# A change to a kernel

A Trainium2 kernel in Tile. Each change is traced through the code before it is run; then its result is given, and at the end why.

## The inputs

From the reference program:

~~~python
D_MODEL = 1024
BATCH = 1
SEQ = 256
DEPTH = 2
GRID_W = 64
Q_BLOCK = 128
HEAD_DIM = 64
ROPE_THETA = 10000.0
EPS = 1e-6
NEG_INF = -1e30
A_HEADS = 8
A_KV_HEADS = 2
B_HEADS = 8
B_BRANCHES = ((128, 1), (512, 4), (2048, 16))
NUM_BUCKETS = 32
REL_MAX_DISTANCE = 1024
C_HEADS = 16
C_Q_RANK = 256
C_KV_RANK = 128
C_NOPE_DIM = 64
C_ROPE_DIM = 32
C_V_DIM = 64
D_FF = 4 * D_MODEL
A_Q_W = A_HEADS * HEAD_DIM
A_KV_W = A_KV_HEADS * HEAD_DIM
B_W = B_HEADS * HEAD_DIM
AB_IN_W = A_Q_W + 2 * A_KV_W + 3 * B_W
AB_OUT_IN = A_Q_W + B_W
C_DOWN_W = C_Q_RANK + C_KV_RANK + C_ROPE_DIM
C_QK_DIM = C_NOPE_DIM + C_ROPE_DIM
C_OUT_IN = C_HEADS * C_V_DIM
N_EVEN = (DEPTH + 1) // 2
N_ODD = DEPTH // 2
N_EVEN_2 = (DEPTH + 1) // 2
N_ODD_2 = DEPTH // 2
MIX_WIDTH = D_MODEL
HALF = MIX_WIDTH // 2
ML_HEADS = 4
ML_HD = HALF // ML_HEADS
ML_CHUNK = 64
FOX_HEADS = 8
FOX_HD = HALF // FOX_HEADS
FOX_QBLOCK = 128
SSM_HEADDIM = 64
SSM_HEADS = HALF // SSM_HEADDIM
SSM_GROUPS = 2
SSM_CONV = 4
def setup_inputs(seed=0):
    out = dict(first_inputs(seed))
    for name, value in second_inputs(seed + 1).items():
        if name != "x":
            out[name + "_2"] = value
    return out
def setup_inputs(seed=0):
    import zlib
    import numpy as np
    out = dict(_drawn_inputs(seed))
    spreads = {}
    factors = {'norm_mix_g': 7.033,
     'a_q_norm_g': 8.0,
     'a_k_norm_g': 8.0,
     'c_q_norm_g': 8.0,
     'c_kv_norm_g': 8.0,
     'ev_ml_norm_2': 8.0,
     'od_conv_b_2': 8.0,
     'od_d_skip_2': 8.0,
     'od_ssm_norm_2': 8.0,
     'od_pool_b_2': 8.0,
     'od_pool_scale_2': 3.003,
     'ffn_conv_b_2': 6.512}
    for name, (base, spread) in spreads.items():
        noise = np.random.default_rng([zlib.crc32(name.encode()), seed]).standard_normal(out[name].shape)
        drawn = base * np.exp(spread * noise) if base else spread * noise
        out[name] = __import__('jax').numpy.asarray(drawn.astype(out[name].dtype))
    for name, factor in factors.items():
        out[name] = (out[name] * factor).astype(out[name].dtype)
    return out
~~~

## The kernel

This version passes the check below. Parts that the changes do not touch are left out, as marked.

~~~python
import math
from contextlib import ExitStack
import numpy as np
import concourse.bass as bass
import concourse.tile as tile
from concourse import mybir
from concourse._compat import with_exitstack
F32 = mybir.dt.float32
F32R = mybir.dt.float32r
AF = mybir.ActivationFunctionType
ALU = mybir.AluOpType
AX = mybir.AxisListType
P = 128
S = 256
D = 1024
KT = D // P
# ... lines 17 to 19 left out
RAWS = 3
PIECE = 2048
SUB = 512
# ... lines 23 to 28 stand in the diff
N_FF1 = 4096
N_FF2 = 2816
def _cols(*spans):
    return np.concatenate([np.arange(a, b) for a, b in spans])
def _mla_q_cols(pair):
    out = []
    for h in (2 * pair, 2 * pair + 1):
        b = h * 96
        nope = np.arange(b, b + 64)
        x1 = np.arange(b + 64, b + 80)
        x2 = np.arange(b + 80, b + 96)
        rope = [x1, x2, x2, x1]
        out += [nope, *rope] if h % 2 == 0 else [*rope, nope]
    return np.concatenate(out)
def weight_plan():
    plan = []
    def xs(name, idx, cols, kts=range(KT), nk=4):
        kts = list(kts)
        for i in range(0, len(kts), nk):
            plan.append((name, idx, kts[i:i + nk], cols))
    def ws(name, idx, cols, kts=range(KT), w=256):
        for i in range(0, len(cols), w):
            plan.append((name, idx, list(kts), cols[i:i + w]))
    def down(name, idx, kts, lo=0):
        for i in range(0, len(kts), 2):
            plan.append((name, idx, kts[i:i + 2], np.arange(D)))
    def mlp(idx):
        up = lambda i: ws("mlp_w1", idx, np.arange(256 * i, 256 * i + 256))
        xs("mlp_w1", idx, np.arange(512))
# ... lines 58 to 63 left out
    def ffn(idx):
        cc = lambda t: _cols((128 * t, 128 * t + 128), (N_FF2 + 128 * t, N_FF2 + 128 * t + 128))
        xs("ffn_w_up_2", idx, np.concatenate([cc(0), cc(1)]))
        for i in range(1, 11):
            ws("ffn_w_up_2", idx, cc(2 * i))
            ws("ffn_w_up_2", idx, cc(2 * i + 1))
            if 2 <= i < 10:
# ... lines 71 to 77 stand in the diff
        ws("ab_w_in", 0, np.arange(768 + 256 * i, 1024 + 256 * i))
        ws("ab_w_in", 0, np.arange(1280 + 256 * i, 1536 + 256 * i))
    down("ab_w_out", 0, list(range(8)))
    mlp(0)
    xs("c_w_down", 0, np.arange(256, 416), nk=8)
    xs("c_w_down", 0, np.arange(256), nk=8)
    ukv = np.arange(2048).reshape(16, 128)
    plan.append(("c_w_ukv", 0, [0], ukv[:, 64:].ravel()))
    for q, d in ((0, None), (1, 0), (2, 1), (3, 2), (None, 3)):
        if q is not None:
            plan.append(("c_w_uq|c_w_ukv", 0, [q], None))
        if d is not None:
            down("c_w_out", 0, [2 * d, 2 * d + 1])
    mlp(1)
    xs("ev_w_in_2", 0, np.arange(1024, 1536))
    ws("ev_w_in_2", 0, np.concatenate([_cols((2052, 2056), (3592, 3600)), np.full(20, 2052), _cols((2048, 2052)), np.full(28, 2048)]))
    ws("ev_w_in_2", 0, np.arange(512, 1024))
    ws("ev_w_in_2", 0, np.arange(0, 512))
    xs("ev_w_in_2", 0, np.arange(1536, 2048))
    xs("ev_w_in_2", 0, np.arange(2056, 2568))
    xs("ev_w_in_2", 0, np.arange(2568, 3080))
    xs("ev_w_in_2", 0, np.arange(3080, 3592))
    down("ev_w_out_2", 0, list(range(8)))
    ffn(0)
    xs("od_w_in_2", 0, np.arange(1544, 2056))
    ws("od_w_in_2", 0, np.concatenate([np.arange(1536, 1544), np.full(56, 1536)]))
    ws("od_w_in_2", 0, np.arange(1024, 1536))
    ws("od_w_in_2", 0, np.arange(512, 1024))
    xs("od_w_in_2", 0, np.arange(0, 512))
# ... lines 107 to 109 left out
def lay_weights(inputs):
    parts, sizes = [], []
    src = {}
# ... lines 113 to 135 left out
def shape_tables():
# ... lines 137 to 154 left out
    off = np.arange(-255, 256)
# ... lines 156 to 196 left out
        self.tiles, self.rings = {}, {}
        for i, name in enumerate(self.ENGINES):
            setattr(self, name, Engine(self, getattr(nc, name), name, i))
    def tile(self, ap):
        key = ap.tensor.name
        if key not in self.tiles:
            tag = getattr(ap.tensor, "tag", None)
            n = math.prod(ap.tensor.shape[1:]) // GRAIN + 1
            new = self.tiles[key] = Tracked(n)
            if tag is not None:
                ring = self.rings.setdefault(tag, [])
                meta = ap.tensor.tag_meta
                if meta is not None and meta.bufs and len(ring) >= meta.bufs:
                    new.read[:] = self.last(ring[-meta.bufs])
                ring.append(new)
        return self.tiles[key]
# ... lines 213 to 221 left out
        at = np.array([ap.offset % ap.ap[0][0] if ap.ap[0][0] else ap.offset])
# ... lines 223 to 282 left out
class Kern:
# ... lines 284 to 287 left out
        self.const = pool("const", 1)
        self.wraw = pool("wraw", RAWS)
# ... lines 290 to 306 left out
        self.off = np.concatenate([[0], np.cumsum([P * n for n in sizes])]).tolist()
        self.raw, self.w = {}, {}
# ... lines 309 to 314 left out
        self.ratio = 0.0
# ... lines 316 to 324 left out
    def scr(self, shape):
        return self.scrp.tile(shape, F32, tag="s4", name="s4", bufs=3)
    def scr2(self, shape):
        return self.scrp.tile(shape, F32, tag="s2", name="s2", bufs=5)
    def tiny(self, n):
        return self.tn.tile([P, n], F32, tag="tiny", name="tiny")
    def bcast(self, out, name, off, n):
        src = self.a[name]
        self.nc.sync.dma_start(out=out, in_=bass.AP(tensor=src.tensor, offset=src.offset + off, ap=[[0, P], [1, n]]))
    def dmas(self, ahead=RAWS):
        while self.n_dma < min(self.n_split + ahead, len(self.sizes)):
            i, n = self.n_dma, self.sizes[self.n_dma]
            t = self.wraw.tile([P, PIECE], F32, tag="raw", name="raw")
            self.nc.sync.dma_start(
                out=t[:, :n], in_=self.a["weights"][self.off[i]:self.off[i + 1]].rearrange("(p n) -> p n", p=P)
            )
            self.raw[i] = t
            self.n_dma += 1
    def split_step(self):
        i = self.n_split
        n = self.sizes[i]
        if self.part == 0:
            hi = self.wsp.tile([P, PIECE], F32R, tag="hi", name="hi")
            lo = self.wsp.tile([P, PIECE], F32R, tag="lo", name="lo")
            self.w[i] = (hi, lo)
        hi, lo = self.w[i]
        raw = self.raw[i]
# ... lines 352 to 362 left out
    def piece(self, name, nk):
# ... lines 364 to 369 left out
        hi, lo = self.w[i]
# ... lines 371 to 416 left out
    def mark(self, name, *more):
        self.marks[name] = self.done(*more)
# ... lines 419 to 425 left out
    def defer(self, fn, *more):
        self.n_defer += 1
        self.deferred.append((self.done(*more), self.n_defer, fn))
    def need(self, *marks):
        for mark in marks:
            while mark not in self.marks:
                self.splits()
                t = min(self.deferred)[0] if self.deferred else math.inf
                times = [e[1] for e in self.bg if isinstance(e[1], (int, float))]
                times += [self.marks[e[1]] for e in self.bg if not isinstance(e[1], (int, float)) and e[1] in self.marks]
                u = min(times, default=math.inf)
                assert min(t, u) < math.inf, mark
                if t <= u:
                    self.defer_step()
                else:
                    self.bg_step(True)
# ... lines 442 to 454 left out
    def split_from(self, hi, lo, src):
        self.nc.scalar.activation(out=hi, in_=src, func=AF.Copy)
        self.nc.vector.tensor_tensor(out=lo, in0=src, in1=hi.bitcast(F32), op=ALU.subtract)
    def xt_tile(self):
        t = self.xp.tile([P, 2, KT, S], F32R, tag="xt", name="xt")
        return t
    def unit_x(self, w, xt, ncols, npieces, post, mid=None, kind="acc"):
        nk = KT // npieces
        pieces = []
        for h in range(2):
            acc = self.ps([P, 512], kind)
            t = slice(h * P, h * P + P)
            for j in range(npieces):
                if h == 0:
# ... lines 469 to 475 stand in the diff
                            self.hold = False
                        xh = xt[:, 0, kt, t]
# ... lines 478 to 484 stand in the diff
                if h == 1:
                    self.free(pieces[j])
            post(h, acc)
    def unit_w(self, w, xt, post, kind="acc", nkt=KT):
# ... lines 489 to 491 left out
        for j in range(2):
            for kt in range(nkt):
                self.mm3w(acc[:, j], xt[:, 0, kt], xt[:, 1, kt], wh[:, kt, j * P:j * P + P],
                          wl[:, kt, j * P:j * P + P], kt == 0, kt == nkt - 1)
# ... lines 496 to 498 left out
    def unit_gates(self, w, xt, post):
        pc = self.piece(w, KT)
        acc = self.ps([P, S], "acc")
        for kt in range(KT):
            self.mm3w(acc[:64], xt[:, 0, kt], xt[:, 1, kt], pc[1][:, kt], pc[2][:, kt], kt == 0, kt == KT - 1)
# ... lines 504 to 506 left out
        self.nc.scalar.activation(out=t, in_=acc[:64], func=AF.Copy)
# ... lines 508 to 512 left out
        self.defer(go)
    def down_piece(self, acc, pc, x, h, start, stop, cs=(0, 1)):
        _, wh, wl = pc
        for c in cs:
            for k in range(2):
                xh, xl = x(k)
                t = slice(h * P, h * P + P)
# ... lines 520 to 522 left out
    def down_last(self, acc, w, xs, post, mid, needs=None, start=False):
        n = len(xs)
        pcs = []
        for i in range(n):
            if needs:
                self.need(*needs(i))
            pcs.append(self.piece(w, 2))
            for c in range(2):
                self.down_piece(acc, pcs[i], xs[i], 0, start and i == 0, i == n - 1, (c,))
# ... lines 532 to 537 left out
        for c in range(2):
            for i in range(n):
                if c == 1 and i == n - 1:
                    mid()
                self.down_piece(acc, pcs[i], xs[i], 1, start and i == 0, i == n - 1, (c,))
            post(1, c, acc[1][c])
        self.free(*pcs)
    def rstd(self, ss, scale, eps):
        nc = self.nc
        n = ss.shape[-1]
        sd, rs = self.tiny(n), self.tiny(n)
        nc.scalar.activation(out=sd, in_=ss, func=AF.Sqrt, scale=scale, bias=self.eps[:, eps:eps + 1])
        nc.vector.reciprocal(out=rs, in_=sd)
        return rs
    def gain(self, name, off):
# ... lines 553 to 574 stand in the diff
        nc.vector.bn_aggr(out=mv, in_=st)
        sd, rs = self.tiny(1), self.tiny(1)
        nc.scalar.activation(out=sd, in_=mv[:, 1:2], func=AF.Sqrt, bias=self.eps[:, 1:2])
        for c in range(2):
            sl = slice(c * 512, c * 512 + 512)
            nc.vector.scalar_tensor_tensor(out=res[:, h, sl], in0=res[:, h, sl], scalar=mv[:, 0:1], in1=g[:, sl],
                                           op0=ALU.subtract, op1=ALU.mult)
        nc.vector.reciprocal(out=rs, in_=sd)
        for c in range(2):
            sl = slice(c * 512, c * 512 + 512)
# ... lines 585 to 598 stand in the diff
        hT = self.xp.tile([P, 4, 2, 2, S], F32R, tag="xt", name="hT")
        load()
        if gated:
# ... lines 602 to 606 left out
        def up_mlp(u, p):
# ... lines 608 to 611 left out
            hi = hT[:, u % 4, 0].rearrange("p a b -> p (a b)")
            lo = hT[:, u % 4, 1].rearrange("p a b -> p (a b)")
            self.split_from(hi, lo, q)
        def up_ffn(u, p):
            c = [self.lay.tile([P, S], F32, tag=f"c{g}", name=f"c{g}", bufs=2) for g in range(2)]
            for g in (1, 0):
                w = cw[:, u, g]
                nc.scalar.activation(out=c[g], in_=p[:, g], func=AF.Identity, scale=w[:, 2:3], bias=w[:, 3:4])
            for s in (1, 2):
                for g in (1, 0):
                    w = cw[:, u, g]
                    nc.vector.scalar_tensor_tensor(out=c[g][:, s:], in0=p[:, g, :S - s], scalar=w[:, 2 - s:3 - s],
                                                   in1=c[g][:, s:], op0=ALU.mult, op1=ALU.add)
# ... lines 625 to 629 left out
            self.split_from(hT[:, s, 0, k], hT[:, s, 1, k], q)
        up = up_ffn if gated else up_mlp
        slot = (lambda u: u // 2) if gated else (lambda u: u)
# ... lines 633 to 639 left out
        self.unit_x(up_w, xt, 512, 2, post0, part_b, kind="s")
# ... lines 641 to 673 left out
    def exp_rows(self, p, src, nb, hh, n, scale=1.0):
# ... lines 675 to 679 left out
    def attend(self, npairs, logits, v, out, name, prep=None, add=None, causal=False, when=None,
# ... lines 681 to 700 left out
        def stage_t(i, h):
            if h == 0:
                pt[i] = self.scr([P, 2, 2, S])
            nk = 1 if causal and h == 0 else 2
# ... lines 705 to 709 left out
            dst = pt[i][:, :, 0:nk, h * P:h * P + P]
# ... lines 711 to 714 left out
        def stage_o(i):
# ... lines 716 to 726 left out
            hi, lo = out(i)
# ... lines 728 to 733 left out
        while o < npairs:
            c = []
            bank = self.clock.free("s", 3)
            if t > 2 * o + 1 and (after is None or after in self.marks):
# ... lines 738 to 742 left out
            if s < n2 and s - t < N_P and (prep is None or q > i) and (key is None or key in self.marks):
                free = bank if self.any_kind() == "s" else self.clock.free("acc", 4)
                c.append((max(at_s.get(i, 0.0), self.marks.get(key, 0.0), free), 2))
            if prep and q < npairs and s >= 2 * q - 2:
                c.append((bank, 3))
            if not c:
                yield after if key is None or key in self.marks else key
                continue
            ok = [e for e in c if e[0] <= self.now]
            if not ok and not forced:
                forced = True
                yield min(c)[0]
                continue
# ... lines 756 to 767 left out
                s += 1
            else:
                prep(q)
# ... lines 771 to 794 stand in the diff
        box = {}
        def load():
            if box:
                return
            box["g"] = self.gain(f"{which}_g_2", layer * D)
            box["b"] = self.gain(f"{which}_b_2", layer * D)
        st = [self.tiny(12), self.tiny(12)]
        def store(h, c):
            if last:
                sl = slice(c * 512, c * 512 + 512)
                nc.sync.dma_start(out=self.a["out"][h * P:h * P + P, sl], in_=self.res[:, h, sl])
        def post(h, c, acc):
            sl = slice(c * 512, c * 512 + 512)
            nc.vector.scalar_tensor_tensor(out=self.res[:, h, sl], in0=self.res[:, h, sl], scalar=ALPHA, in1=acc,
                                           op0=ALU.mult, op1=ALU.add)
            nc.vector.bn_stats(out=st[h][:, 6 * c:6 * c + 6], in_=self.res[:, h, sl])
            if c == 1:
                self.ln_part(h, box["g"], box["b"], st[h], lambda c: store(h, c))
        def mid():
            if not last:
                box["xt"] = self.xt_tile()
                self.tr_half(self.res[:, 0], box["xt"], 0)
        def part_b():
            self.tr_half(self.res[:, 1], box["xt"], 1)
        return load, post, mid, part_b, box
    def project(self, w, oT, order, needs, close):
        load, post, mid, part_b, box = close
        self.closing = True
        acc = [[self.ps([P, 512], "acc") for _ in range(2)] for _ in range(2)]
        x = lambda d: (lambda k: (oT[:, 0, order[d] * 2 + k], oT[:, 1, order[d] * 2 + k]))
        self.need(*needs(order[0]))
        pc = self.piece(w, 2)
        for h in range(2):
            self.down_piece(acc, pc, x(0), h, True, False)
        self.free(pc)
        def last(i):
            if i == 2:
                self.need(*needs(order[3]))
            return needs(order[i + 1])
        load()
        self.down_last(acc, w, [x(1), x(2), x(3)], post, mid, last)
        assert not self.bg and not self.deferred
        self.closing = False
        return part_b, box
    def finish(self, stage):
        if self.stop == stage:
            for h in range(2):
                self.nc.sync.dma_start(out=self.a["out"][h * P:h * P + P, :], in_=self.res[:, h])
            return True
        return False
    def run(self):
        nc, a = self.nc, self.a
        self.res = self.big.tile([P, 2, D], F32, name="res")
        self.ident = self.const.tile([P, P], F32, name="ident")
        self.eps = self.const.tile([P, 2], F32, name="eps")
# ... lines 850 to 866 stand in the diff
            return
        part_b, box = close[3:]
        with self.tc.tile_pool(name="l1", bufs=1) as self.lay:
# ... lines 870 to 876 stand in the diff
            return
        part_b, box = close[3:]
        with self.tc.tile_pool(name="l2", bufs=1) as self.lay:
            part_b, box = self.layer2(box["xt"], part_b)
        if self.finish("mix2"):
            return
        close = self.close_ln("ln2", 0)
        with self.tc.tile_pool(name="f2", bufs=1) as self.lay:
            self.ffn(box["xt"], part_b, True, 0, *close[:3])
        if self.finish("ffn0"):
            return
        part_b, box = close[3:]
        with self.tc.tile_pool(name="l3", bufs=1) as self.lay:
            part_b, box = self.layer3(box["xt"], part_b)
        if self.finish("mix3"):
            return
# ... lines 893 to 908 stand in the diff
            self.bcast(gq[:, i, 0], nm, 0, 64)
            self.bcast(gq[:, i, 1, 0:32], nm, 32, 32)
            self.bcast(gq[:, i, 1, 32:64], nm, 0, 32)
        rb, tmp = L([32, 8], "rb"), L([32, 3, 512], "vb")
        oh, lnc, f8 = tmp[:, 0], tmp[:8, 1], tmp[:8, 2]
        nc.sync.dma_start(out=rb, in_=a["rel_bias"])
# ... lines 915 to 918 left out
        def biases():
            p = self.ps([8, 512])
            self.mm(p, rb, oh)
            nc.vector.tensor_tensor(out=f8, in0=p, in1=lnc, op=ALU.add)
            nc.sync.dma_start(out=fd, in_=f8)
            nc.sync.dma_start(out=gd[:, :].rearrange("h (p j) -> h p j", p=P),
                              in_=fd[:, :].unsqueeze(1).to_broadcast([8, P, 512]))
# ... lines 926 to 932 left out
        va = L([P, 2, 2, 192], "va")
        nc.gpsimd.memset(va, 0.0)
        qbT = L([P, 4, S], "qT", bufs=2)
# ... lines 936 to 942 stand in the diff
            nc.scalar.activation(out=sq, in_=src, func=AF.Square)
            bc = lambda x: x.unsqueeze(1).to_broadcast([P, n, x.shape[-1]])
            nc.vector.tensor_reduce(out=ss, in_=sq, axis=AX.X, op=ALU.add)
            rs = self.rstd(ss, 1.0 / 64, 0)
            nc.vector.tensor_tensor(out=t1, in0=src, in1=bc(tab[:, i, 0, h]), op=ALU.mult)
            nc.vector.tensor_tensor(out=t2[:, :, 0:32], in0=src[:, :, 32:64], in1=bc(tab[:, i, 1, h, 0:32]), op=ALU.mult)
            nc.vector.tensor_tensor(out=t2[:, :, 32:64], in0=src[:, :, 0:32], in1=bc(tab[:, i, 1, h, 32:64]), op=ALU.mult)
            if scale != 1.0:
                nc.vector.tensor_scalar(out=rs, in0=rs, scalar1=scale, scalar2=None, op0=ALU.mult)
            nc.vector.tensor_tensor(out=t1, in0=t1, in1=t2, op=ALU.add)
            return t1, rs, t2
        def post_q(h, acc):
            t1, rs, t2 = normed_rope(acc.rearrange("p (n d) -> p n d", d=64), 0, h, 8, 0.125)
            nc.vector.tensor_tensor(out=t2, in0=t1, in1=rs.unsqueeze(2).to_broadcast([P, 8, 64]), op=ALU.mult)
            def go():
                p = self.ps([P, 4, P])
                f = t2.rearrange("p n d -> p (n d)")
# ... lines 960 to 965 stand in the diff
            kk = self.scr2([P, 2, 256])
            kv = kk.rearrange("p g (e d) -> p g e d", d=64)
            nc.gpsimd.memset(kv[:, :, 1:3], 0.0)
            for e in (0, 3):
                nc.vector.tensor_tensor(out=kv[:, :, e], in0=t1, in1=rs.unsqueeze(2).to_broadcast([P, 2, 64]), op=ALU.mult)
            vv = va[:, h].rearrange("p g (e d) -> p g e d", d=64)
            for e in (0, 2):
                nc.scalar.activation(out=vv[:, :, e], in_=acc[:, 128:256].rearrange("p (g d) -> p g d", d=64), func=AF.Copy)
            def go():
                p = self.ps([P, 2, 2, P])
                for g in range(2):
                    for e in range(2):
                        self.tr(p[:, g, e], kk[:, g, e * P:e * P + P])
                nc.vector.tensor_copy(out=kaT[:, :, :, h * P:h * P + P], in_=p)
# ... lines 980 to 991 stand in the diff
            nc.sync.dma_start(out=t, in_=bass.AP(tensor=g.tensor, offset=g.offset + 127, ap=[[511, P], [P * 512, 2], [1, 384]]))
            ft[i] = t
        def logits(i, h, p):
            for j in range(2):
                if i < 4:
                    self.mm(p[:, j], qaT[:, i, h * P:h * P + P], kaT[:, i // 2, j])
                else:
# ... lines 999 to 1006 stand in the diff
            return va[:, k, i // 2, 64 * j:64 * j + P] if i < 4 else vb[:, k, i - 4, 64 * j:64 * j + P]
        for i in range(3):
# ... lines 1009 to 1015 stand in the diff
        self.unit_x(("ab_w_in", 0), xt, 512, 2, post_v)
        def post_q2(p, i):
            nc.scalar.activation(out=qbT[:, 2 * i:2 * i + 2], in_=p, func=AF.Copy, scale=0.125)
        def post_k2(p, i):
            nc.scalar.activation(out=kbT[0:64, 2 * i:2 * i + 2, 0], in_=p[0:64], func=AF.Copy)
            nc.vector.tensor_copy(out=kbT[64:128, 2 * i:2 * i + 2, 1], in_=p[64:128])
            self.mark(("qk", i))
# ... lines 1023 to 1029 stand in the diff
        gqk = L([P, 384], "gqk")
        self.bcast(gqk[:, 0:256], "c_q_norm_g", 0, 256)
        self.bcast(gqk[:, 256:384], "c_kv_norm_g", 0, 128)
# ... lines 1033 to 1042 left out
        def post_kv(h, acc):
            ss = self.tiny(1)
            junk = self.scr2([P, 128])
            nc.scalar.activation(out=junk, in_=acc[:, 0:128], func=AF.Square, accum_out=ss)
            rs = self.rstd(ss, 1.0 / 128, 0)
# ... lines 1048 to 1053 left out
            nc.vector.scalar_tensor_tensor(out=t[:, 0:128], in0=acc[:, 0:128], scalar=rs, in1=gqk[:, 256:384],
                                           op0=ALU.mult, op1=ALU.mult)
            bc = lambda x: x.unsqueeze(1).to_broadcast([P, 4, 32])
            nc.vector.tensor_tensor(out=t[:, 128:256].rearrange("p (r d) -> p r d", d=32), in0=bc(t1), in1=bc(t2), op=ALU.add)
            def go():
# ... lines 1059 to 1061 left out
                tt = slice(h * P, h * P + P)
# ... lines 1063 to 1070 left out
        def post_q(h, acc):
            ss = self.tiny(1)
            junk = self.scr2([P, 256])
            nc.scalar.activation(out=junk, in_=acc[:, 0:256], func=AF.Square, accum_out=ss)
            rs = self.rstd(ss, 1.0 / 256, 0)
# ... lines 1076 to 1087 left out
        def values(h, pc):
            _, wh, wl = pc
            t = slice(h * P, h * P + P)
            for c in range(2):
                acc = self.ps([P, 512], "acc")
                sl = slice(c * 512, c * 512 + 512)
                self.mm3x(acc, cT[:, 0, 2, t], cT[:, 1, 2, t], wh[:, 0, sl], wl[:, 0, sl], True, True)
                vv = v[:, h, 4 * c:4 * c + 4].rearrange("p g (e d) -> p g e d", d=64)
                nc.scalar.activation(out=vv[:, :, 0:3:2], in_=acc.rearrange("p (g e d) -> p g e d", g=4, e=2), func=AF.Copy)
                self.tick()
        self.unit_x(("c_w_down", 0), xt, 160, 1, post_kv, part_b)
        self.unit_x(("c_w_down", 0), xt, 256, 1, post_q)
        oT = self.xt_tile()
        self.need("q")
        qT = {}
        wq = {}
        def prep(i):
# ... lines 1105 to 1112 left out
            nc.scalar.activation(out=kT[0:64, b, 0], in_=pk[0:64], func=AF.Copy)
# ... lines 1114 to 1121 left out
            nc.vector.tensor_tensor(out=t, in0=pq, in1=rq, op=ALU.mult)
        def logits(i, h, p):
            for j in range(2):
# ... lines 1125 to 1139 stand in the diff
        e, z, z2, q = T("e"), T("z"), T("z2"), T("q")
        gp = nc.gpsimd
        nc.scalar.activation(out=e, in_=x, func=AF.Abs)
        nc.scalar.activation(out=e, in_=e, func=AF.Exp, scale=-1.0)
        nc.vector.tensor_scalar(out=z, in0=e, scalar1=2.0, scalar2=None, op0=ALU.add)
# ... lines 1145 to 1147 left out
        gp.tensor_scalar(out=q, in0=z2, scalar1=1.0 / 17, scalar2=1.0 / 15, op0=ALU.mult, op1=ALU.add)
        for n in (13, 11, 9, 7, 5, 3, 1):
            gp.tensor_tensor(out=q, in0=q, in1=z2, op=ALU.mult)
            gp.tensor_scalar(out=q, in0=q, scalar1=1.0 / n, scalar2=None, op0=ALU.add)
# ... lines 1152 to 1154 left out
    def layer2(self, xt, part_b):
        nc, a, lay = self.nc, self.a, self.lay
        L = lambda shape, name, **k: lay.tile(shape, F32, tag=name, name=name, **k)
        def rows(*src):
            t = self.gb.tile([P, D], F32, tag="g", name="g")
            for i, (nm, off, n) in enumerate(src):
                self.bcast(t[:, i * 512:i * 512 + n], nm, off, n)
# ... lines 1162 to 1184 left out
        gk = L([P, 2, 3, 12], "gk")
# ... lines 1186 to 1222 left out
        def post_qk(p, i, kq):
            for j in range(2):
                n = 2 * i + j
                nc.scalar.activation(out=qk[:, 4 * kq + n], in_=p[:, j], func=AF.Identity, scale=sc if kq else 1.0,
                                     bias=bq[:, n:n + 1] if kq else bch[:, 4 + n:5 + n])
# ... lines 1228 to 1235 left out
        oT = self.xt_tile()
        def mlstm():
# ... lines 1238 to 1254 left out
            def two(n):
# ... lines 1256 to 1264 left out
                dst = hml[:, :, n * P:n * P + P]
                nc.vector.tensor_tensor(out=dst, in0=o[:, :, 0:P], in1=d.unsqueeze(2).to_broadcast([P, 2, P]), op=ALU.mult)
# ... lines 1267 to 1280 left out
            rs = self.rstd(mvar[:, :, 1], 1.0, 1)
            yield "mo"
            for h in range(2):
                for n in range(4):
                    dst = hml[:, h, n * P:n * P + P]
                    m = 4 * h + n
                    nc.vector.tensor_scalar(out=dst, in0=dst, scalar1=mvar[:, m, 0:1], scalar2=rs[:, m:m + 1],
                                            op0=ALU.subtract, op1=ALU.mult)
                nc.vector.tensor_tensor(out=hml[:, h], in0=hml[:, h], in1=gate[:, h], op=ALU.mult)
            yield self.done()
            for h in range(2):
                p = self.ps([P, 4, P])
                for k in range(4):
                    self.tr(p[:, k], hml[:, h, k * P:k * P + P])
                t = slice(h * P, h * P + P)
                self.split_from(oT[:, 0, 0:4, t], oT[:, 1, 0:4, t], p)
# ... lines 1297 to 1303 stand in the diff
            nc.scalar.activation(out=g, in_=g, func=AF.Exp, scale=-1.0)
            nc.vector.tensor_scalar(out=g, in0=g, scalar1=1.0, scalar2=None, op0=ALU.add)
            nc.vector.reciprocal(out=g, in_=g)
            nc.vector.tensor_tensor(out=g, in0=g, in1=mln, op=ALU.mult)
            if h:
                self.mark("mo")
        self.unit_x(("ev_w_in_2", 0), xt, 512, 2, post_mo)
        b_fq, b_fk = rows(("ev_b_in_2", 2056, D))
        fT = [None, L([P, 8, S], "t8b")]
        def post_fkq(kq, b):
            def post(h, acc):
                t = self.scr([P, 8, 66])
                nc.vector.tensor_tensor(out=t[:, :, 0:64], in0=acc.rearrange("p (n d) -> p n d", d=64),
                                        in1=b.rearrange("p (n d) -> p n d", d=64), op=ALU.add)
                if kq:
                    nc.vector.memset(t[:, :, 64], 8.0)
                else:
                    nc.vector.tensor_scalar(out=t[:, :, 64], in0=gk[:, h, 2, 4:12], scalar1=-1.0, scalar2=None, op0=ALU.mult)
                def go():
                    for c in range(2):
# ... lines 1324 to 1326 left out
                        dst = fT[kq][0:65, 4 * c:4 * c + 4, h * P:h * P + P]
                        nc.scalar.activation(out=dst, in_=p[:65], func=AF.Copy, scale=0.125 if kq else 1.0)
                    if not kq and h:
                        self.mark("fqk")
                self.defer(go)
            return post
        self.unit_x(("ev_w_in_2", 0), xt, 512, 2, post_fkq(1, b_fq))
        self.need("ml")
        fT[0] = L([P, 8, S], "t8a")
        self.unit_x(("ev_w_in_2", 0), xt, 512, 2, post_fkq(0, b_fk))
        fv = L([P, 2, 4, 192], "v")
        nc.gpsimd.memset(fv[:, :, :, 64:128], 0.0)
        def post_fv(h, acc):
            vv = fv[:, h].rearrange("p g (e d) -> p g e d", d=64)
            s4 = lambda x: x.rearrange("p (g e d) -> p g e d", g=4, e=2)
            nc.vector.tensor_tensor(out=vv[:, :, 0:3:2], in0=s4(acc), in1=s4(b_fv), op=ALU.add)
        self.unit_x(("ev_w_in_2", 0), xt, 512, 2, post_fv)
        def logits(i, h, p):
            n = S if h else P
            for j in range(2):
                self.mm(p[:, j, :n], fT[1][0:65, 2 * i + j, h * P:h * P + P], fT[0][0:65, 2 * i + j, :n])
# ... lines 1348 to 1354 stand in the diff
        return self.project(("ev_w_out_2", 0), oT, [0, 1, 2, 3], needs, close)
    def layer3(self, xt, part_b):
        nc, a, lay = self.nc, self.a, self.lay
        L = lambda shape, name, **k: lay.tile(shape, F32, tag=name, name=name, **k)
# ... lines 1359 to 1371 left out
        u = self.scr([P, 2, 512])
        oT = self.xt_tile()
        def post_u(h, acc):
            nc.scalar.activation(out=u[:, h], in_=acc, func=AF.Copy)
        self.unit_x(("od_w_in_2", 0), xt, 512, 2, post_u, part_b)
        def pools():
            yield self.done()
            for i in range(2):
# ... lines 1380 to 1385 left out
                nc.scalar.activation(out=t, in_=p, func=AF.Copy)
# ... lines 1387 to 1390 left out
                for j in range(2):
                    g = 2 * i + j
                    r = self.scr2([P, S])
                    nc.vector.tensor_scalar(out=r, in0=q[:, j], scalar1=bs[:, g:g + 1], scalar2=bs[:, 4 + g:5 + g],
                                            op0=ALU.add, op1=ALU.mult)
                    self.split_from(oT[:, 0, 4 + g], oT[:, 1, 4 + g], r)
# ... lines 1397 to 1403 stand in the diff
        nc.gpsimd.memset(dtok, 0.0)
        acs = L([P, S], "acs")
        ac = L([P, 2, 8], "ac")
        col = L([P, 3, 8], "col")
        def post_dt(p):
            nc.vector.tensor_tensor(out=dr, in0=p[:, :, 0:8], in1=b8[:, 0].unsqueeze(1).to_broadcast([P, 2, 8]), op=ALU.add)
            q = self.log1p_exp([P, 2, 8], dr, "d")
            nc.vector.scalar_tensor_tensor(out=dt, in0=dr, scalar=0.0, in1=q, op0=ALU.max, op1=ALU.add)
            na = self.tiny(8)
# ... lines 1413 to 1415 left out
            self.defer(dt2, "gpsimd")
        def dt2():
# ... lines 1418 to 1422 left out
            for h in range(2):
                t = slice(h * P, h * P + P)
                nc.vector.tensor_tensor_scan(out=acs[:, t], data0=one, data1=p[:, t], initial=0.0, op0=ALU.mult, op1=ALU.add)
            self.defer(dt3)
        def dt3():
# ... lines 1428 to 1431 left out
            self.defer(dt4)
        def dt4():
            p = self.ps([P, 8])
            self.mm(p, self.ident[:, 127:128].to_broadcast([P, P]), ac[:, 0])
            nc.vector.tensor_tensor(out=col[:, 2], in0=p, in1=ac[:, 0], op=ALU.subtract)
# ... lines 1437 to 1454 left out
        def post_x(p, i):
            xT = self.scr2([P, 2, S])
            conv(p, 2 * i, xT)
            def go():
# ... lines 1459 to 1462 left out
                sl = slice(256 * i, 256 * i + 256)
# ... lines 1464 to 1479 left out
        def ssd():
# ... lines 1481 to 1501 left out
            for n in range(10):
# ... lines 1503 to 1513 left out
                sl, so = slice(64 * m, 64 * m + 64), slice(64 * (m % 4), 64 * (m % 4) + 64)
                self.mm(o[:, 0, so], w[:, 0:P], xd[:, 0, sl])
                self.mm(o[:, 1, so], w[:, P:256], xd[:, 0, sl], True, False)
                self.mm(o[:, 1, so], w[:, 256:384], xd[:, 1, sl], False, True)
                yield self.now
                if m % 4 == 3:
                    g = m // 4
                    sg = slice(256 * g, 256 * g + 256)
                    for h in range(2):
# ... lines 1523 to 1525 left out
                        nc.vector.tensor_tensor(out=y[:, h, sg], in0=o[:, h], in1=x[:, h, sg], op=ALU.add)
            yield "z"
            ss = self.tiny(2)
            for h in range(2):
                nc.vector.tensor_tensor(out=y[:, h], in0=y[:, h], in1=zs[:, h], op=ALU.mult)
                junk = self.scr2([P, 512])
                nc.scalar.activation(out=junk, in_=y[:, h], func=AF.Square, accum_out=ss[:, h:h + 1])
            rs = self.rstd(ss, 1.0 / 512, 1)
            for h in range(2):
                nc.vector.scalar_tensor_tensor(out=y[:, h], in0=y[:, h], scalar=rs[:, h:h + 1], in1=sn, op0=ALU.mult, op1=ALU.mult)
            yield self.done()
            for h in range(2):
                p = self.ps([P, 4, P])
                for k in range(4):
                    self.tr(p[:, k], y[:, h, k * P:k * P + P])
                t = slice(h * P, h * P + P)
                self.split_from(oT[:, 0, 0:4, t], oT[:, 1, 0:4, t], p)
# ... lines 1543 to 1556 stand in the diff
        return self.project(("od_w_out_2", 0), oT, [2, 3, 0, 1], needs, close)
@with_exitstack
def tile_two_blocks(ctx: ExitStack, tc: tile.TileContext, a, sizes, stop=None):
# ... lines 1560 to 1566 stand in the diff
    import concourse.bacc as _bacc
    import concourse.tile as _tile
    from concourse import mybir as _mybir
    from concourse.bass_utils import run_bass_kernel_spmd as _run
    inp = {k: np.asarray(v) for k, v in inputs.items()}
    arrays, args = {}, {}
    nc = _bacc.Bacc("TRN2", target_bir_lowering=False, num_devices=1)
    def give(name, arr):
        arr = np.ascontiguousarray(arr)
        arrays[f"in_{name}"] = arr
        args[name] = nc.dram_tensor(f"in_{name}", arr.shape, _mybir.dt.from_np(arr.dtype), kind="ExternalInput").ap()
    give("x", inp["x"][0])
    w, sizes = lay_weights(inp)
# ... lines 1580 to 1585 stand in the diff
    for i in range(2):
        c = per_channel([*inp["ffn_conv_w_2"][i], inp["ffn_conv_b_2"][i]])
        conv.append(c.reshape(P, 2, 22, 4).transpose(0, 2, 1, 3).reshape(P, -1))
    give("ffn_conv", np.stack(conv))
    give("od_conv", per_channel([*inp["od_conv_w_2"][0], inp["od_conv_b_2"][0]]).reshape(P, -1))
    give("ev_b_ch", inp["ev_b_in_2"][0][:1024].reshape(8, P).T)
    give("od_pool_w", inp["od_pool_w_2"][0].transpose(1, 0, 2).reshape(P, -1))
    give("od_pool_bs", np.concatenate([inp["od_pool_b_2"][0].reshape(4, P), inp["od_pool_scale_2"][0].reshape(4, P)], 0).T)
    for name, t in shape_tables().items():
        give(name, t)
    args["out"] = nc.dram_tensor("out", (S, D), F32, kind="ExternalOutput").ap()
# ... lines 1597 to 1599 left out
    return r.results[0]["out"].reshape(1, S, D)
~~~

## The check

Each version is built for the chip and then run in the instruction-level simulator with its race detector on. The run must end, and the outputs must be finite and agree with the reference within bounds. A version can fail by a data race, a semaphore race, a deadlock, NaN or inf, wrong values, a read of memory that it has not written, or a refusal by the build. The simulator fills memory that was never written with NaN and refuses most reads of bytes that still belong to an earlier tile. Tile gives a tile its slot at its first write; tiles of one tag take their slots in the order in which the code first writes them, while other ready work may be reordered; a deadlock over slots is found when the kernel is built.

## Change 1, to the kernel above

~~~diff
--- before.py
+++ after.py
@@ -23,6 +23,13 @@
 LAG = 400.0
 LAG_LATE = 2500.0
 NEAR = 3
+RATIO1 = 0.9
+RATIO2 = 3.0
+RATIO3 = 0.8
+RATIO4 = 2.0
+RATIO5 = 0.8
+RATIO6 = 0.8
+RATIO7 = 1.5
 AHEAD = 4
 N_P = 4
 N_PT = 2
@@ -71,7 +78,7 @@
                 down("ffn_w_down_2", idx, [2 * (i - 2), 2 * (i - 2) + 1])
         for d in (8, 9, 10):
             down("ffn_w_down_2", idx, [2 * d, 2 * d + 1])
-    xs("ab_w_in", 0, np.arange(0, 512))
+    xs("ab_w_in", 0, np.arange(0, 512), nk=2)
     xs("ab_w_in", 0, np.arange(512, 768), nk=8)
     xs("ab_w_in", 0, np.arange(1792, 2304))
     for i in range(2):
@@ -469,7 +476,7 @@
                     pieces.append(self.piece(w, nk))
                 _, wh, wl = pieces[j]
                 for k0 in range(0, nk, 4):
-                    for k in range(k0, k0 + 4):
+                    for k in range(k0, min(k0 + 4, nk)):
                         kt = j * nk + k
                         if mid and h == 0 and kt == KT - 2:
                             mid()
@@ -478,7 +485,7 @@
                         self.mm(acc[:, :ncols], xh, wh[:, k], kt == 0, False)
                         self.mm(acc[:, :ncols], xh, wl[:, k], False, False)
                         self.tick()
-                    for k in range(k0, k0 + 4):
+                    for k in range(k0, min(k0 + 4, nk)):
                         kt = j * nk + k
                         self.mm(acc[:, :ncols], xt[:, 1, kt, t], wh[:, k], False, kt == KT - 1)
                         self.tick()
@@ -553,22 +560,23 @@
         g = self.gb.tile([P, D], F32, tag="g", name="g")
         self.bcast(g, name, off, D)
         return g
-    def rms_part(self, h, c, g, src, dst, ss):
+    def rms_part(self, h, c, dst, ss, g=None):
         nc = self.nc
         sl = slice(c * 512, c * 512 + 512)
         x = self.res[:, h, sl]
         junk = self.scr2([P, 512])
         nc.scalar.activation(out=junk, in_=x, func=AF.Square, accum_out=ss[:, c:c + 1])
+        if c == 1:
+            nc.vector.tensor_scalar(out=ss[:, 2:3], in0=ss[:, 0:1], scalar1=1.0 / D, scalar2=1e-6, op0=ALU.mult, op1=ALU.add)
+        if g is not None:
+            nc.vector.tensor_tensor(out=x, in0=x, in1=g[:, sl], op=ALU.mult)
         if c == 0:
-            nc.vector.tensor_tensor(out=src[:, sl], in0=x, in1=g[:, sl], op=ALU.mult)
             return
-        nc.vector.tensor_scalar(out=ss[:, 2:3], in0=ss[:, 0:1], scalar1=1.0 / D, scalar2=1e-6, op0=ALU.mult, op1=ALU.add)
-        nc.vector.tensor_tensor(out=src[:, sl], in0=x, in1=g[:, sl], op=ALU.mult)
         sd, rs = self.tiny(1), self.tiny(1)
         nc.scalar.activation(out=sd, in_=ss[:, 1:2], func=AF.Sqrt, scale=1.0 / D, bias=ss[:, 2:3])
         nc.vector.reciprocal(out=rs, in_=sd)
-        nc.vector.tensor_scalar(out=dst[:, 0:512], in0=src[:, 0:512], scalar1=rs, scalar2=None, op0=ALU.mult)
-        nc.scalar.activation(out=dst[:, sl], in_=src[:, sl], func=AF.Copy, scale=rs)
+        nc.vector.tensor_scalar(out=dst[:, 0:512], in0=self.res[:, h, 0:512], scalar1=rs, scalar2=None, op0=ALU.mult)
+        nc.scalar.activation(out=dst[:, sl], in_=x, func=AF.Copy, scale=rs)
     def ln_part(self, h, g, b, st, done):
         nc, res = self.nc, self.res
         mv = self.tiny(2)
@@ -585,14 +593,23 @@
             nc.vector.scalar_tensor_tensor(out=res[:, h, sl], in0=res[:, h, sl], scalar=rs, in1=b[:, sl],
                                            op0=ALU.mult, op1=ALU.add)
             done(c)
-    def tr_half(self, src, xt, h, cs=(0, 1)):
-        for c in cs:
+    def tr_half(self, src, xt, h, g=None):
+        nc = self.nc
+        t = slice(h * P, h * P + P)
+        for c in range(2):
             p = self.ps([P, 4, P])
             for k in range(4):
                 kt = 4 * c + k
                 self.tr(p[:, k], src[:, kt * P:kt * P + P])
-            t = slice(h * P, h * P + P)
-            self.split_from(xt[:, 0, 4 * c:4 * c + 4, t], xt[:, 1, 4 * c:4 * c + 4, t], p)
+            if g is None:
+                self.split_from(xt[:, 0, 4 * c:4 * c + 4, t], xt[:, 1, 4 * c:4 * c + 4, t], p)
+                continue
+            for k in range(4):
+                kt = 4 * c + k
+                hi, gk = xt[:, 0, kt, t], g[:, kt:kt + 1]
+                nc.scalar.activation(out=hi, in_=p[:, k], func=AF.Copy, scale=gk)
+                nc.vector.scalar_tensor_tensor(out=xt[:, 1, kt, t], in0=p[:, k], scalar=gk, in1=hi.bitcast(F32),
+                                               op0=ALU.mult, op1=ALU.subtract)
     def ffn(self, xt, part_b, gated, layer, load, post, mid):
         up_w, down_w = [((n + "_2") if gated else n, layer) for n in (("ffn_w_up", "ffn_w_down") if gated else ("mlp_w1", "mlp_w2"))]
         nc = self.nc
@@ -771,24 +788,26 @@
                 at_s[q] = self.done()
                 q += 1
             yield self.now
-    def close_rms(self, name, off, in_place=False):
+    def close_rms(self, gains=None):
         nc = self.nc
         src, ss = [None, None], [None, None]
+        g = None if gains is None else self.gcols[:, 8 * gains:8 * gains + 8]
         box = {}
         def load():
-            if not box:
-                box["g"] = self.gain(name, off)
+            if gains is None:
+                box["g"] = self.gain("final_norm_g", 0)
         def post(h, c, acc):
             sl = slice(c * 512, c * 512 + 512)
             nc.vector.tensor_tensor(out=self.res[:, h, sl], in0=acc, in1=self.res[:, h, sl], op=ALU.add)
             if c == 0:
-                src[h], ss[h] = self.scr([P, D]), self.tiny(3)
-            self.rms_part(h, c, box["g"], src[h], self.res[:, h] if in_place else src[h], ss[h])
+                ss[h] = self.tiny(3)
+                src[h] = self.res[:, h] if gains is None else self.scr([P, D])
+            self.rms_part(h, c, src[h], ss[h], box.get("g"))
         def mid():
             box["xt"] = self.xt_tile()
-            self.tr_half(self.res[:, 0] if in_place else src[0], box["xt"], 0)
+            self.tr_half(src[0], box["xt"], 0, g)
         def part_b():
-            self.tr_half(self.res[:, 1] if in_place else src[1], box["xt"], 1)
+            self.tr_half(src[1], box["xt"], 1, g)
         return load, post, mid, part_b, box
     def close_ln(self, which, layer, last=False):
         nc = self.nc
@@ -850,17 +869,19 @@
         nc.vector.memset(self.eps[:, 0:1], 1e-6)
         nc.vector.memset(self.eps[:, 1:2], 1e-5)
         nc.scalar.preload_act_table(AF.Sqrt)
-        nc.sync.dma_start(out=self.res[:, 0], in_=a["x"][0:P, :])
-        g0 = self.gain("norm_mix_g", 0)
+        self.gcols = self.const.tile([P, 32], F32, name="gcols")
+        for c in range(2):
+            nc.sync.dma_start(out=self.res[:, 0, c * 512:c * 512 + 512], in_=a["x"][0:P, c * 512:c * 512 + 512])
         nc.sync.dma_start(out=self.ident, in_=a["ident"])
-        self.dmas(1)
+        nc.sync.dma_start(out=self.gcols, in_=a["gains"])
+        self.dmas(2)
         nc.sync.dma_start(out=self.res[:, 1], in_=a["x"][P:S, :])
         self.dmas()
         with self.tc.tile_pool(name="l0", bufs=1) as self.lay:
-            part_b, box = self.layer0(g0)
+            part_b, box = self.layer0()
         if self.finish("mix0"):
             return
-        close = self.close_rms("norm_mix_g", D)
+        close = self.close_rms(1)
         with self.tc.tile_pool(name="f0", bufs=1) as self.lay:
             self.ffn(box["xt"], part_b, False, 0, *close[:3])
         if self.finish("mlp0"):
@@ -870,7 +891,7 @@
             part_b, box = self.layer1(box["xt"], part_b)
         if self.finish("mix1"):
             return
-        close = self.close_rms("final_norm_g", 0, in_place=True)
+        close = self.close_rms()
         with self.tc.tile_pool(name="f1", bufs=1) as self.lay:
             self.ffn(box["xt"], part_b, False, 1, *close[:3])
         if self.finish("first"):
@@ -893,16 +914,18 @@
         close = self.close_ln("ln2", 1, last=True)
         with self.tc.tile_pool(name="f3", bufs=1) as self.lay:
             self.ffn(box["xt"], part_b, True, 1, *close[:3])
-    def layer0(self, g0):
+    def layer0(self):
         nc, a, lay = self.nc, self.a, self.lay
         L = lambda shape, name, **k: lay.tile(shape, F32, tag=name, name=name, **k)
         xt = self.xt_tile()
         xs = [self.scr([P, D]) for _ in range(2)]
-        for h in range(2):
+        def normed(h):
             ss = self.tiny(3)
             for c in range(2):
-                self.rms_part(h, c, g0, xs[h], xs[h], ss)
-        self.tr_half(xs[0], xt, 0)
+                self.rms_part(h, c, xs[h], ss)
+        normed(0)
+        self.tr_half(xs[0], xt, 0, self.gcols[:, 0:8])
+        self.defer(lambda: normed(1))
         rope, gq = self.scr2([P, 2, 2, 64]), self.scr2([P, 2, 2, 64])
         nc.sync.dma_start(out=rope, in_=a["rope_ax"].rearrange("p (s h d) -> p s h d", s=2, h=2))
         for i, nm in enumerate(("a_q_norm_g", "a_k_norm_g")):
@@ -936,7 +959,6 @@
         kbT = L([P, 4, 2, S], "kbT")
         nc.gpsimd.memset(kbT, 0.0)
         oT = self.xt_tile()
-        self.defer(biases)
         def normed_rope(src, i, h, n, scale):
             sq, t1, t2 = (self.scr2([P, n, 64]) for _ in range(3))
             ss = self.tiny(n)
@@ -960,6 +982,9 @@
                 for k in range(4):
                     self.tr(p[:, k], f[:, k * P:k * P + P])
                 nc.scalar.activation(out=qaT[:, :, h * P:h * P + P], in_=p, func=AF.Copy)
+                if h == 0:
+                    biases()
+                    self.mark("bias")
             self.defer(go)
         def post_kv(h, acc):
             t1, rs, t2 = normed_rope(acc[:, :128].rearrange("p (n d) -> p n d", d=64), 1, h, 2, 1.0)
@@ -980,12 +1005,12 @@
                 if h == 1:
                     self.mark("ka")
             self.defer(go)
-        self.unit_x(("ab_w_in", 0), xt, 512, 2, post_q, lambda: self.tr_half(xs[1], xt, 1))
+        self.unit_x(("ab_w_in", 0), xt, 512, 4, post_q, lambda: self.tr_half(xs[1], xt, 1, self.gcols[:, 0:8]))
+        self.unit_x(("ab_w_in", 0), xt, 256, 1, post_kv)
+        self.need("bias")
         vb = L([P, 2, 4, 192], "vb")
         nc.gpsimd.memset(vb, 0.0)
-        self.unit_x(("ab_w_in", 0), xt, 256, 1, post_kv)
         ft = {}
-        close = self.close_rms("norm_mlp_g", 0)
         def load_f(i):
             t = self.scr([P, 2, 384]) if i == 2 else self.gb.tile([P, 2, 384], F32, tag="g", name="ft")
             g = gd[2 * i:2 * i + 2, :]
@@ -999,8 +1024,6 @@
                     self.mm(p[:, j], qbT[:, i - 4, h * P:h * P + P], kbT[:, i - 4, j])
             if h == 0 and i == 5:
                 load_f(3)
-            if h == 0 and i == 6:
-                close[0]()
         def add(i, h, j):
             return None if i < 4 else ft[i - 4][:, j, P:P + S] if h == 0 else ft[i - 4][:, j, 0:S]
         def v(i, j, k):
@@ -1009,7 +1032,7 @@
             load_f(i)
         self.go(self.attend(8, logits, v, lambda i: (oT[:, 0, i], oT[:, 1, i]), "a", add=add,
                             when=lambda i: "ka" if i < 4 else ("qk", i // 2 - 2)))
-        self.ratio = 0.9
+        self.ratio = RATIO1
         def post_v(h, acc):
             vv = vb[:, h].rearrange("p g (e d) -> p g e d", d=64)
             nc.scalar.activation(out=vv[:, :, 0:3:2], in_=acc.rearrange("p (g e d) -> p g e d", g=4, e=2), func=AF.Copy)
@@ -1023,7 +1046,8 @@
         for i in range(2):
             self.unit_w(("ab_w_in", 0), xt, lambda p, i=i: post_q2(p, i))
             self.unit_w(("ab_w_in", 0), xt, lambda p, i=i: post_k2(p, i))
-        return self.project(("ab_w_out", 0), oT, [0, 1, 2, 3], lambda d: [("a", 2 * d), ("a", 2 * d + 1)], close)
+        return self.project(("ab_w_out", 0), oT, [0, 1, 2, 3], lambda d: [("a", 2 * d), ("a", 2 * d + 1)],
+                            self.close_rms(2))
     def layer1(self, xt, part_b):
         nc, a, lay = self.nc, self.a, self.lay
         L = lambda shape, name, **k: lay.tile(shape, F32, tag=name, name=name, **k)
@@ -1125,15 +1149,13 @@
                 self.mm(p[:, j], qT[i][:, j, h * P:h * P + P], kT[:, i % 2, j])
         self.go(self.attend(8, logits, lambda i, j, k: v[:, k, i, 64 * j:64 * j + P],
                             lambda i: (oT[:, 0, i], oT[:, 1, i]), "c", prep=prep, after="v"))
-        self.ratio = 3.0
+        self.ratio = RATIO2
         pc = self.piece(("c_w_ukv", 0), 1)
         for h in range(2):
             values(h, pc)
         self.free(pc)
         self.mark("v")
-        close = self.close_rms("norm_mlp_g", D)
-        close[0]()
-        return self.project(("c_w_out", 0), oT, [0, 1, 2, 3], lambda d: [("c", 2 * d), ("c", 2 * d + 1)], close)
+        return self.project(("c_w_out", 0), oT, [0, 1, 2, 3], lambda d: [("c", 2 * d), ("c", 2 * d + 1)], self.close_rms(3))
     def log1p_exp(self, shape, x, name):
         nc = self.nc
         T = lambda n: self.lay.tile(shape, F32, tag=name + n, name=name + n)
@@ -1297,7 +1319,7 @@
                 yield self.now
             self.mark("ml")
         self.go(mlstm())
-        self.ratio = 0.8
+        self.ratio = RATIO3
         def post_mo(h, acc):
             g = gate[:, h]
             nc.vector.tensor_tensor(out=g, in0=acc, in1=b_mo, op=ALU.add)
@@ -1348,7 +1370,7 @@
         add = lambda i, h, j: maskq if h else maskq[:, P:]
         self.go(self.attend(4, logits, lambda i, j, k: fv[:, k, i, 64 * j:64 * j + P],
                             lambda i: (oT[:, 0, 4 + i], oT[:, 1, 4 + i]), "f", add=add, causal=True, when=lambda i: "fqk"))
-        self.ratio = 2.0
+        self.ratio = RATIO4
         needs = lambda d: ["ml"] if d < 2 else [("f", 2 * d - 4), ("f", 2 * d - 3)]
         close = self.close_ln("ln1", 0)
         close[0]()
@@ -1397,7 +1419,7 @@
                 self.mark(("p", i))
                 yield self.now
         self.go(pools())
-        self.ratio = 0.8
+        self.ratio = RATIO5
         dr = L([P, 2, 8], "dr")
         dt = L([P, 2, 8], "dt")
         dtok = L([P, 2, P], "dtok")
@@ -1543,14 +1565,14 @@
                 yield self.now
             self.mark("ssd")
         self.go(ssd())
-        self.ratio = 0.8
+        self.ratio = RATIO6
         zs = self.scr([P, 2, 512])
         def post_z(h, acc):
             nc.scalar.activation(out=zs[:, h], in_=acc, func=AF.Silu)
             if h:
                 self.mark("z")
         self.unit_x(("od_w_in_2", 0), xt, 512, 2, post_z)
-        self.ratio = 1.5
+        self.ratio = RATIO7
         needs = lambda d: ["ssd"] if d < 2 else [("p", d - 2)]
         close = self.close_ln("ln1", 1)
         close[0]()
@@ -1560,7 +1582,7 @@
     k = Kern(ctx, tc, a, sizes, stop)
     with tc.manual_schedule():
         k.run()
-_PLAIN = ["norm_mix_g", "norm_mlp_g", "a_q_norm_g", "a_k_norm_g", "rel_bias", "c_q_norm_g", "c_kv_norm_g",
+_PLAIN = ["a_q_norm_g", "a_k_norm_g", "rel_bias", "c_q_norm_g", "c_kv_norm_g",
           "final_norm_g", "ev_b_in_2", "ev_ml_norm_2", "od_dt_bias_2", "od_a_log_2", "od_d_skip_2", "od_ssm_norm_2",
           "ln1_g_2", "ln1_b_2", "ln2_g_2", "ln2_b_2"]
 def kernel(**inputs):
@@ -1580,6 +1602,8 @@
     give("weights", w)
     for name in _PLAIN:
         give(name, inp[name] if name == "rel_bias" else inp[name].reshape(-1))
+    gains = np.concatenate([inp["norm_mix_g"], inp["norm_mlp_g"]], 0)
+    give("gains", gains.reshape(4, KT, P).transpose(2, 0, 1).reshape(P, -1))
     def per_channel(rows):
         return np.concatenate([r.reshape(1, -1, P) for r in rows], 0).transpose(2, 1, 0)
     conv = []
~~~

### Trace

1. The hunks, in the diff's order.
 - Constants `RATIO1`..`RATIO7` are added.
 - `weight_plan`: the first `ab_w_in` block goes from `nk=4` to `nk=2`, so 4 pieces instead of 2.
 - `unit_x`: both inner loops get the bound `min(k0 + 4, nk)`.
 - `rms_part`: no separate `src`; the gain is optional and is applied in place on `self.res`.
 - `tr_half`: `cs` is dropped. An optional `g` scales each transposed block as it leaves PSUM, through `xt[:, 0, kt, t]` and `xt[:, 1, kt, t]`.
 - `close_rms(gains)`: takes columns of `gcols`; a broadcast gain (tag `g`) only for the final norm.
 - `run`: new const tile `gcols` [128, 32]; x half 0 comes in two DMAs; `dmas(2)`.
 - `layer0`: `normed(1)` is deferred; `biases` moves into the h == 0 `go` of `post_q`, with mark "bias"; `vb` is made after `need("bias")`; the gain load in `logits` goes.
 - `layer1`: `close_rms(3)`, no early load. Ratios become names, with the old values.
 - Host: `norm_mix_g` and `norm_mlp_g` leave `_PLAIN`; `gains` is given.

2. Ratios. The old values 0.9, 3.0, 0.8, 2.0, 0.8, 0.8, 1.5 equal RATIO1 to RATIO7 in order of use. Nothing changes.

3. Pieces. Does the stream still match its consumer? `xs(..., nk=2)` over 8 kts gives [0,1], [2,3], [4,5], [6,7], each 2 * 512 = 1024 elements per partition. `unit_x(..., 512, 4, post_q, ...)` has nk = 8 // 4 = 2.
 - j = 0: k0 = 0 only, k = 0, 1, kt = 0, 1; the start flag `kt == 0` is on the first `mm`.
 - j = 2: kt = 4, 5.
 - j = 3: kt = 6, 7; `mid` is called at kt = 6, and the stop flag comes at kt = 7 in the second loop.
 Without the `min`, k would reach 3 past two slabs; with it, no. For nk = 4 and nk = 8 the `min` changes nothing. A piece of 1024 is a multiple of `SUB` = 512, and shorter pieces already exist (160 * 8 = 1280). It fits `PIECE` = 2048.

4. Held pieces. Pieces are freed only under `if h == 1: self.free(pieces[j])`, so four are held at the end of h = 0. Is there room in the hi/lo ring? The `wsp` pool's depth and `piece` are in lines left out. `project` holds three through `down_last`. The printed lines neither give a ring of three nor rule it out; this stays a residual risk. No sum can be formed.

5. Gain columns. `np.concatenate([norm_mix_g, norm_mlp_g], 0)` holds 4 * 1024 values in rows mix0, mix1, mlp0, mlp1. `reshape(4, KT, P).transpose(2, 0, 1)` puts channel kt*128 + p of row r at [p, 8r + kt]. Uses: layer0's input takes 0:8 (mix0), layer0's close takes 2 (mlp0), the close of the first MLP takes 1 (mix1), layer1's close takes 3 (mlp1). These match the old names and offsets. After a transpose the partition is the channel within block kt, so `g[:, kt:kt + 1]` is the right per-partition scalar. `gcols` is written by its DMA before `layer0` traces any reader. Growth is 128 bytes per partition.

6. New evacuation. `activation(out=hi, in_=p[:, k], func=AF.Copy, scale=gk)` gives hi = round(p*g); the old `rms_part` already used Copy with a [P,1] scale. `scalar_tensor_tensor(... op0=mult, op1=subtract)` gives p*g - hi. It has one PSUM tensor and one SBUF tensor, so the limit of one PSUM tensor input that the Trainium skill's PSUM page sets for VectorE holds. The output dtype is the one `split_from` writes. All operands start at partition 0.
 Could ScalarE read block k+1 while VectorE reads block k in one bank? The PSUM page makes that a collision even for two reads. Tile serialises two engines on one bank of one tensor, so the pair is ordered. `up_ffn` has the same shape: ACT reads `p[:, g]`, then DVE reads it. The raw dependency on `hi` is tracked as well.

7. `rms_part` values. With g None: c = 0 writes ss[0]; c = 1 writes ss[1] and ss[2] = ss[0]/D + 1e-6, then sqrt(ss[1]/D + ss[2]). dst = res * rs and res stays as the residual. With the final gain: Square reads x before `x *= g` in each half, the dependency on `res` orders them, and both halves of `res` hold x*g when rs multiplies them. The final value is x*g*rs, as before. In that branch `dst` is `self.res[:, h]`; the DVE operand and result coincide exactly, so there is no partial overlap of the kind the VectorE page warns of.

8. `close_rms` names. `box.get("g")` needs `load()` first: `ffn` calls `load()` before its posts. For gains 1, 2, 3 it is None, and `load` does nothing. The `if not box` guard is gone, but the printed second callers (`close[0]()` in layer0 and layer1) are gone too. `src[h]` from `scr` is first written at c = 1, in both halves, before `mid` or `part_b` transposes it.

9. Is xs[1] written before `tr_half(xs[1], xt, 1, ...)` reads it? `self.defer(lambda: normed(1))` stamps it with `self.done()` after half 0's transpose. The call must be popped before kt = 6 of h = 0. Ahead of that stand six kts, 18 matmuls of 512 columns, each followed by `self.tick()`, and the weights of pieces 0 to 2, plus piece 3, which is fetched before `mid`. Half 0's `xt` feeds those matmuls, so the modelled time should be past the stamp. The body of `tick` and the effect of `hold` are left out, so this rests on the modelled clock, not on a `need`. If it were not popped, the transposes would read unwritten bytes. It is the softest place in the diff.

10. scr2 order. junk0, junk1, rope, gq, then junk for half 1: five buffers, and later tiles wait for `rope` and `gq`, whose readers set up the tables. The writes follow code order, and no cycle shows in the printed lines.

11. `vb`. `tmp` is `L([32, 3, 512], "vb")`, the same tag with bufs=1 as `vb`. The memset of `vb` is safe if it is traced after the last use of oh, lnc and f8. `self.need("bias")` stands before `vb = L(...)`, and `biases()` runs before `self.mark("bias")` in the same `go`. That `go` is in the deferred list or already done, so `need` pops it or passes. The slot is safe, and more firmly than before. `post_kv` writes `va`, not `vb`.

12. `gd` is written in `biases`; `load_f(i)` comes after `need`, so DRAM is written before it is read. Tag `g` now has only ft0, ft1 and ft3 in layer0, with two entries fewer (g0 and the close gain). ft3 at i == 5 may take ft0's slot, whose reader is i = 4. No wait is added.

13. `dmas(2)` then `dmas()` issue raw 0, 1, 2 with `RAWS` = 3 slots. The split x load writes disjoint halves, each read at its own c.

14. Weighing. Indices, gains, operands and the shared `vb` slot close. The riskiest new access is the read of xs[1] in `mid`, closed in practice by the ticks of the 18 matmuls before it; next is the ring that holds four pieces. Neither shows a failing line. The forecast is a pass, with the left-out scheduler as the main doubt.

Verdict before the run: it passes the check (chance of passing: 83 in 100).

### Result

The version passed the check.

## Why change 1 passed

A near version deadlocked:

~~~text
DeadlockException: Deadlock detected!
Tile vb_351 (needed by I-352, InstMemset from kernel.py::259) is waiting for a slot of tag 'vb' (without tag= or offset=, a tile's tag is its name) of pool 'l0' (bufs=1); all of that tag's slots are held by vb_164.
Tile raw_462 (needed by I-463, InstDMACopy from kernel.py::259) is waiting for a slot of tag 'raw' (without tag= or offset=, a tile's tag is its name) of pool 'wraw' (bufs=3); all of that tag's slots are held by raw_228, raw_238, raw_327.
If the tiles on a line above must be live at the same time, raise bufs= for their tag or give some of them another tag.
  line 1619, in kernel: with _tile.TileContext(nc) as tc:
~~~

From that version to this one:

~~~diff
--- before.py
+++ after.py
@@ -983,6 +983,7 @@
                     self.tr(p[:, k], f[:, k * P:k * P + P])
                 nc.scalar.activation(out=qaT[:, :, h * P:h * P + P], in_=p, func=AF.Copy)
-                if h:
+                if h == 0:
                     biases()
+                    self.mark("bias")
             self.defer(go)
         def post_kv(h, acc):
@@ -1006,7 +1007,8 @@
             self.defer(go)
         self.unit_x(("ab_w_in", 0), xt, 512, 4, post_q, lambda: self.tr_half(xs[1], xt, 1, self.gcols[:, 0:8]))
+        self.unit_x(("ab_w_in", 0), xt, 256, 1, post_kv)
+        self.need("bias")
         vb = L([P, 2, 4, 192], "vb")
         nc.gpsimd.memset(vb, 0.0)
-        self.unit_x(("ab_w_in", 0), xt, 256, 1, post_kv)
         ft = {}
         def load_f(i):
~~~

The fragile place is tag "vb" of pool `l0` (bufs=1), which two tiles share. `tmp`, created as `L([32, 3, 512], "vb")`, holds `oh`, `lnc` and `f8`, and `biases()` uses all three. The later `vb = L([P, 2, 4, 192], "vb")` takes the slot at its memset, so the safe place for that memset is in code order after the last use of `tmp`.

In the near version `biases()` sat in the deferred `go` under `if h:`. That `go` is queued only when `post_q(1)` ends the first `unit_x`. The next lines created and cleared `vb`, and nothing forced the `go` out first. The memset I-352 then waited for the slot of vb_164, that is `tmp`, the only earlier tile of that tag in the printed code, whose remaining uses were emitted behind it. The message names exactly that pair: vb_351 waiting, vb_164 holding. The wait of raw_462 likely follows from the stuck work.

Here `biases()` runs in the `go` of h == 0, followed by `self.mark("bias")`, and `self.need("bias")` stands before `vb`. `need` loops until the mark exists, running deferred work, so every use of `tmp` is emitted first. The deciding rule comes from the message, the stated check and `tc.manual_schedule()`: one slot, taken at the first write in code order, and a written order fixed on each engine, so that a waiting write holds up everything written after it on its engine. Whether `need` alone, with `if h:` kept, would suffice was not run.

On a chip. No chip run of this version is shown, and a pass in the simulator leaves that open.

The trace in hindsight. The forecast was right. Step 11 decided it: it names the shared tag, bufs=1 and `need("bias")`.

Step 9 is false in "18 matmuls of 512 columns, each followed by `self.tick()`": the first loop issues two matmuls per tick, so six kts give 18 matmuls but 12 ticks. Step 14 repeats it in "the ticks of the 18 matmuls". Step 3 is false in "shorter pieces already exist (160 * 8 = 1280)": 1280 exceeds 1024; the gates piece, 64 * 8 = 512, is the shorter one. Step 10 counts one junk tile for half 1, but `normed(1)` calls `rms_part` twice and so takes two: its list is six tiles over the five buffers of tag `s2`.

Steps 4 and 9 rested on left-out lines (the `wsp` depth, the body of `tick`). The pass settles both for this build: four held pieces fit, and xs[1] was written before its transposes.

To carry over. When deferred work uses a tile whose bufs=1 tag is taken again by a later tile, check that something forces that work to be emitted before the later tile's first write, as `need` on a mark does here; queueing it earlier in the source does not by itself force that.
